# A change to a kernel

A Trainium2 kernel in raw Bass. Each change is traced through the code before it is run; then its result is given, and at the end why.

## The inputs

From the reference program:

~~~python
D_MODEL = 1024
BATCH = 1
SEQ = 512
DEPTH = 4
N_MIXERS = 3
N_A = (DEPTH + 2) // 3
N_B = (DEPTH + 1) // 3
N_C = DEPTH // 3
D_RNN = 1280
A_HEADS = 16
A_HEAD_DIM = D_RNN // A_HEADS
A_CONV = 4
LRU_C = 8.0
D_SGU = D_MODEL
SGU_CHUNK = 128
SGU_GROUPS = 8
SGU_GROUP_DIM = D_SGU // SGU_GROUPS
D_CONV = D_MODEL
C_CONV = 3
D_FF = 4 * D_MODEL
EPS = 1e-6
DEPTH_2 = 1
HEAD_DIM = 64
RWKV_HEADS = 16
RWKV_DIM = RWKV_HEADS * HEAD_DIM
DECAY_LORA = 64
AAA_LORA = 64
GATE_LORA = 160
GN_EPS = HEAD_DIM * 1e-5
RWKV_IN = 3 * RWKV_DIM + DECAY_LORA + AAA_LORA + GATE_LORA
DIL_GROUPS = ((128, 1), (512, 4), (2048, 16))
HEADS_PER_GROUP = 4
ATTN_HEADS = 3 * HEADS_PER_GROUP
ATTN_DIM = ATTN_HEADS * HEAD_DIM
ATTN_OUT_DIM = HEADS_PER_GROUP * HEAD_DIM
IN_SPLITS = (RWKV_DIM, RWKV_DIM, RWKV_DIM, DECAY_LORA, AAA_LORA, GATE_LORA,
             ATTN_DIM, ATTN_DIM, ATTN_DIM, D_MODEL, D_MODEL)
N_IN = RWKV_IN + 3 * ATTN_DIM + 2 * D_MODEL
MEM_LEN = 256
XATTN_HEADS = 4
def setup_inputs(seed=0):
    out = dict(first_inputs(seed))
    for name, value in second_inputs(seed + 1).items():
        if name != "x":
            out[name + "_2"] = value
    return out
def setup_inputs(seed=0):
    import zlib
    import numpy as np
    out = dict(_drawn_inputs(seed))
    spreads = {}
    factors = {'a_gate_a_b': 3.317,
     'norm_mix_g_2': 4.253,
     'a0_2': 4.094,
     'gn_w_2': 8.0,
     'gn_b_2': 8.0,
     'norm_x_g_2': 8.0,
     'norm_mem_g_2': 8.0,
     'norm_ffn_g_2': 11.236,
     'norm_final_g_2': 7.452}
    for name, (base, spread) in spreads.items():
        noise = np.random.default_rng([zlib.crc32(name.encode()), seed]).standard_normal(out[name].shape)
        drawn = base * np.exp(spread * noise) if base else spread * noise
        out[name] = __import__('jax').numpy.asarray(drawn.astype(out[name].dtype))
    for name, factor in factors.items():
        out[name] = (out[name] * factor).astype(out[name].dtype)
    return out
~~~

## The kernel

This version passes the check below. Parts that the changes do not touch are left out, as marked.

~~~python
import math
from contextlib import ExitStack
import concourse.bass as bass
from concourse import mybir
ALU = mybir.AluOpType
ACT = mybir.ActivationFunctionType
AX = mybir.AxisListType
F32 = mybir.dt.float32
F32R = mybir.dt.float32r
P = 128
T = 512
D = 1024
ND = D // P
# ... lines 14 to 20 left out
CH = 64
NC = T // CH
# ... lines 23 to 28 left out
    def __init__(self, name, w, groups, upg, kb, col, row0=0, rhs="x", kind="plain", period=None, swap=False,
                 n=T, only1=False, hook=False):
        self.name, self.w, self.groups, self.upg, self.kb, self.col, self.row0 = name, w, groups, upg, kb, col, row0
        self.rhs, self.kind, self.period, self.swap, self.n, self.only1, self.hook = rhs, kind, period, swap, n, only1, hook
class At:
    def __init__(self, st, i, c, half):
        self.j, self.st, self.c, self.i, self.half_i = i + c, st, c, i, half
    def unit(self, s):
        return self.i * self.st.upg + (self.st.u0 + self.c * self.st.upg + s)
    def slot(self, s):
# ... lines 39 to 60 left out
def build(nc, a, out):
# ... lines 62 to 80 left out
    xh = pers("xh", [P, ND, T], F32R)
    xl = pers("xl", [P, ND, T], F32R)
    ident = pers("ident", [P, P])
    ones = pers("ones", [P, P])
    headones = pers("headones", [P, P])
    rs = pers("rs", [P, T])
    acc = pers("acc", [P, T])
    tmp = pers("tmp", [P, 2, T + 8])
    hf = pers("hf", [P, 2, T])
    sq = hf
# ... lines 91 to 141 left out
    AR = at("AR", 0, [P, NC, NH2, 2, CH])
    BT = at("BT", 32, [P, NC, NH2, CH])
    KT = at("KT", 48, [P, NC, NH2, CH])
    VT = at("VT", 64, [P, NH2, T])
# ... lines 146 to 148 left out
    PCt = at("PC", 94, [P, NC, NH2])
# ... lines 150 to 182 left out
    ps = [ctx.enter_context(nc.psum_tensor(f"ps{i}", [P, T], F32)) for i in range(8)]
    x_spill = nc.dram_tensor("x_spill", [P, ND, T], F32).ap()
    gate_spill = nc.dram_tensor("gate_spill", [16, P, T], F32).ap()
    bonus_spill = nc.dram_tensor("bonus_spill", [ND, P, T], F32).ap()
# ... lines 187 to 191 left out
    evac = sem("tiles_evacuated")
    acted = sem("tiles_acted")
    pooled = sem("pool_done")
    squared = sem("squares_ready")
# ... lines 196 to 200 left out
    def s(name):
        if name not in S:
            S[name] = sem(name)
        return S[name]
    stages = {}
# ... lines 206 to 208 left out
        st = Stage(name, *args, **kw)
        st.u0, st.g0, st.a0, st.q0, st.t0, st.n0 = (count[k] for k in "ugaqtn")
        st.norm = (count["q"], count["n"] - 1)
        back = {"x": ND, "h": 16, "y": 5 * st.upg if st.upg == 2 else ND + 2 * (name == "merge"), "m": None}[st.rhs]
        st.need0 = count["t"] - back if (st.hook or st.rhs in "hy") and back else None
        st.s0 = 8 * count["n"]
        st.nosplit = name in ("l3_mlp_down1", "ffn_down1")
        st.loop = st.kind in ("relu", "resid", "fin", "gelu", "sigm", "scale", "gelusq")
# ... lines 217 to 227 left out
        stages[name] = st
# ... lines 229 to 231 left out
        stages[name] = (count["t"], count["a"])
# ... lines 233 to 236 left out
        stages[name] = (count["q"], count["n"], count["a"], count["t"])
# ... lines 238 to 242 left out
    G_MIX, G_MLP, G_FIN, G_B, G_MIX2, G_X, G_MEM, G_FFN, G_FIN2 = 0, 32, 64, 72, 80, 88, 96, 104, 112
# ... lines 244 to 250 left out
        kind, j = l % 3, l // 3
# ... lines 252 to 293 left out
    def weights(st, j, su):
        if st.kind == "merge":
            return (a["p_rwkv_2"][0], 0, 8, j // 2 * 256) if j % 2 == 0 else (a["p_attn_2"][0], 0, 2, j // 2 * 256)
        return st.w, st.row0 + su * st.kb, st.kb, st.col(j)
    srcs = {"x": (xh, xl), "h": (hh, hl), "y": (yh, yl), "m": (mh, ml)}
    def sp_stage(sp, st):
        def body(p, first):
            for su in range(st.upg):
# ... lines 302 to 304 left out
                sp.dma_start(raw[:, p.slot(su), 0:kb], src).then_inc(landed[p.slot(su)], 16)
        run_groups(sp, st, body)
    def act_split(act, p, su):
        act.wait_ge(landed[p.slot(su)], p.turn(su) * 16 + 16)
        act.wait_ge(units, p.unit(su) + 1)
        nc.scalar.activation(wh[:, p.slot(su)], raw[:, p.slot(su)], ACT.Copy).then_inc(upper, 1)
    def dve_split(dve, p, su):
        dve.wait_ge(upper, p.unit(su) + 1)
        nc.vector.tensor_tensor(wl[:, p.slot(su)], raw[:, p.slot(su)], wh[:, p.slot(su)],
# ... lines 314 to 319 left out
    def pe_stage(pe, st):
        ops = srcs[st.rhs]
        need = (lambda k: st.need0 + k + 1) if st.need0 is not None else None
        def body(p, first):
            banks = [ps[2 * p.pair()], ps[2 * p.pair() + 1]]
            pe.wait_ge(evac, p.group() * 2 + 2)
            for su in range(st.upg):
                slot = p.slot(su)
                kb = st.kb if st.kind != "merge" else (8, 2)[p.c % 2]
                pe.wait_ge(lower, p.unit(su) + 3)
                k0 = su * kb
                terms = ((wh, 0), (wh, 1), (wl, 0))
# ... lines 332 to 345 stand in the diff
                mts = (1,) if st.kind == "lora" and p.c == 1 else (0, 1)
                for k in range(kb):
                    kk = k0 + k
                    if st.kind == "merge" and p.c % 2:
                        kk = ND + k
                    if need and (p.c < 1 or st.kind == "merge"):
# ... lines 352 to 357 stand in the diff
                                                    ops[oi][:, kk, 0:st.n],
                                                    start=k == 0 and su == 0 and n_ == 0,
                                                    stop=k == kb - 1 and su == st.upg - 1 and n_ == 2)
                last.then_inc(units, 1)
            if first:
# ... lines 363 to 370 stand in the diff
        pe.wait_ge(pooled, n[0])
        nc.tensor.matmul(ps[4][:], ones[:], acc[:], start=True, stop=True).then_inc(ssum, 1)
    def act_norm(act, n):
        act.wait_ge(ssum, n[1] + 1)
        nc.scalar.activation(sd[:, 0], ps[4][:], ACT.Sqrt, scale=1.0 / D, bias=small[:, 0:1]).then_inc(rooted, 1)
    def dve_norm(dve, n):
        dve.wait_ge(rooted, n[1] + 1)
        link(nc.vector.reciprocal(rs[:], sd[:, 0]))
    links = [0]
    def link(ins):
        links[0] += 1
        ins.then_inc(chain, 1)
        nc.vector.wait_ge(chain, links[0])
    def col(k, c):
# ... lines 385 to 390 stand in the diff
        def body(p, first):
            split_next(act_split, act, p, st)
            if first:
                act_norm(act, st.norm)
            if custom:
                custom(p)
            for mt in range(2):
                t = p.j * 2 + mt
                if custom or st.kind in ("scale", "resid", "conv4", "tok", "memk", "memv"):
                    continue
                act.wait_ge(evac, p.group() * 2 + 5 + mt)
                if st.kind in ("fin", "gelusq"):
                    act.wait_ge(pooled, p.i * 2 + (st.q0 + 2 * p.c + mt))
                act.wait_ge(evac, 1)
                if st.kind == "relu":
                    nc.scalar.activation(hh[:, bass.ds(t, 1)], tmp[:, mt:mt + 1, 0:T], ACT.Square).then_inc(acted, 1)
                elif st.kind == "fin":
                    if not st.nosplit:
                        nc.scalar.activation(xh[:, bass.ds(t, 1)], x[:, bass.ds(t, 1)], ACT.Copy,
                                             scale=gaincol(st, t)).then_inc(acted, 1)
                    nc.scalar.activation(sq[:, mt:mt + 1], x[:, bass.ds(t, 1)], ACT.Square).then_inc(squared, 1)
                elif st.kind == "gelusq":
                    nc.scalar.activation(dest[:, bass.ds(t, 1)], tmp[:, mt:mt + 1, 0:T], fn).then_inc(acted, 1)
                    act.wait_ge(acted, p.i * 2 + (st.a0 + 2 * p.c + mt + 3))
                    nc.scalar.activation(sq[:, mt:mt + 1], dest[:, bass.ds(t, 1)], ACT.Square).then_inc(squared, 1)
                elif st.kind in ("gelu", "sigm"):
                    nc.scalar.activation(dest[:, bass.ds(t, 1)], tmp[:, mt:mt + 1, 0:T], fn).then_inc(acted, 1)
        run_groups(act, st, body)
    def pool_stage(pool, st):
        if st.kind not in ("relu", "fin", "gelusq"):
            return
        if st.kind in ("fin", "gelusq"):
            pool_norm_start(pool, st.n0)
        def body(p, first):
            for mt in range(2):
                if st.kind == "relu":
                    pool.wait_ge(evac, p.group() * 2 + 5 + mt)
                    nc.gpsimd.tensor_tensor(hf[:, mt], tmp[:, mt, 0:T], tmp[:, mt, 0:T], ALU.mult).then_inc(pooled, 1)
                else:
                    pool.wait_ge(squared, p.i * 2 + (st.s0 + 2 * p.c + mt + 1))
                    pool.wait_ge(pooled, p.i * 2 + (st.q0 + 2 * p.c + mt + 1))
                    nc.gpsimd.tensor_tensor(acc[:], acc[:], sq[:, mt], ALU.add).then_inc(pooled, 1)
# ... lines 433 to 437 left out
    def dve_stage(dve, st, dest=None, custom=None, early=None):
        def body(p, first):
            split_next(dve_split, dve, p, st)
            if first:
                dve_norm(dve, st.norm)
# ... lines 443 to 446 left out
            t0 = p.j * 2
            if custom:
                custom(p, b)
            elif st.kind == "relu":
                for mt in range(2):
                    nc.vector.scalar_tensor_tensor(out=tmp[:, mt, 0:T], in0=ps[b + mt][:], scalar=0.0, in1=rs[:],
                                                   op0=ALU.max, op1=ALU.mult).then_inc(evac, 1)
                for mt in range(2):
                    dve.wait_ge(acted, p.i * 2 + (st.a0 + 2 * p.c + mt + 3))
                    dve.wait_ge(pooled, p.i * 2 + (st.q0 + 2 * p.c + mt + 1))
                    t = t0 + mt
                    nc.vector.tensor_tensor(hl[:, bass.ds(t, 1)], hf[:, mt:mt + 1], hh[:, bass.ds(t, 1)],
                                            ALU.subtract).then_inc(split, 1)
            elif st.kind in ("resid", "fin"):
                for mt in range(2):
                    xt = x[:, bass.ds(t0 + mt, 1)]
                    nc.vector.tensor_tensor(xt, xt, ps[b + mt][:].rearrange("p (a n) -> p a n", a=1),
                                            ALU.add).then_inc(evac, 1)
                if st.kind == "fin" and not st.nosplit:
                    for mt in range(2):
                        t = t0 + mt
                        dve.wait_ge(acted, p.i * 2 + (st.a0 + 2 * p.c + mt + 3))
                        nc.vector.scalar_tensor_tensor(out=xl[:, bass.ds(t, 1)], in0=x[:, bass.ds(t, 1)],
                                                       scalar=gaincol(st, t), in1=xh[:, bass.ds(t, 1)],
                                                       op0=ALU.mult, op1=ALU.subtract).then_inc(split, 1)
            elif st.kind in ("gelu", "sigm", "gelusq", "spill"):
# ... lines 473 to 482 stand in the diff
                                            ps[b + mt][:].rearrange("p (a n) -> p a n", a=1),
                                            rs[:].rearrange("p (a n) -> p a n", a=1), ALU.mult).then_inc(evac, 1)
# ... lines 485 to 495 left out
    GAB, GXB, LAM, CCONV, W0C, A0C, KKC, KAC = 0, 20, 40, 60, 84, 92, 100, 108
# ... lines 497 to 512 left out
    def pool_init(pool):
        pool.sem_inc(lower, 2)
        pool.sem_inc(units, 2)
        pool.sem_inc(evac, 4)
        pool.sem_inc(acted, 2)
        made = s("constants_made")
        nc.gpsimd.memset(ident[:], 0.0).then_inc(made, 1)
        nc.gpsimd.memset(ones[:], 1.0).then_inc(made, 1)
# ... lines 521 to 531 left out
        pool_squares(pool, stages["init"])
    def pool_squares(pool, norm):
        q0, n = norm[0], norm[1]
        pool_norm_start(pool, n)
        for t in range(ND):
            pool.wait_ge(squared, 8 * n + t + 1)
            pool.wait_ge(pooled, q0 + t + 1)
            nc.gpsimd.tensor_tensor(acc[:], acc[:], sq[:, t % 2], ALU.add).then_inc(pooled, 1)
    def pe_init(pe):
# ... lines 541 to 547 left out
        for t in range(ND):
            if t >= 3:
                pe.wait_ge(s("x_set"), t - 2)
# ... lines 551 to 568 stand in the diff
            nc.vector.tensor_copy(prm[i][:, 0:n_rows[i]], ps[7][:, i * P:i * P + n_rows[i]]).then_inc(s("prm_ready"), 1)
        dve.wait_ge(s("prm_ready"), 4)
        nc.vector.tensor_scalar(omu[:, 0:27], prm[3][:, MU:MU + 27], -1.0, 1.0, ALU.mult, ALU.add)
        for t in range(ND):
# ... lines 573 to 583 stand in the diff
        lam = prm[2][:, LAM:LAM + 20]
        lab, e, z, z2, q = (small[:, 4:24], small[:, 24:44], small[:, 44:64], c8[:, 0], c8[:, 1])
# ... lines 586 to 590 left out
        link(nc.vector.reciprocal(z, z))
# ... lines 592 to 599 left out
        link(nc.vector.scalar_tensor_tensor(out=q, in0=q, scalar=2.0, in1=z, op0=ALU.mult, op1=ALU.add))
# ... lines 601 to 613 left out
    def act_upper(act, name, t, f, src=None, to=None):
        act.wait_ge(s(name + "_y"), src if src is not None else t + 1)
        nc.scalar.activation((yh if to is None else to)[:, t], f, ACT.Copy).then_inc(acted, 1)
    def dve_lower_y(dve, name, t, f):
        dve.wait_ge(acted, stages[name][1] + t + 3)
# ... lines 619 to 633 left out
    def dve_conv4(l):
        n, j = f"l{l}", l // 3
        def custom(p, b):
# ... lines 637 to 639 left out
            for mt in range(2):
                t = 2 * p.j + mt
                w = lambda k: col(1, CONVW + (j * 4 + k) * NR + t)
                nc.vector.tensor_tensor(xpad[:, mt, 3:3 + T], ps[b + mt][:], rs[:], ALU.mult).then_inc(evac, 1)
                nc.vector.wait_ge(evac, p.group() * 2 + 5 + mt)
# ... lines 645 to 666 left out
    def act_a(act, l):
        n, j = f"l{l}", l // 3
        for t0 in range(0, NR, 2):
            for t in (t0, t0 + 1):
                act.wait_ge(s("a_band"), done(l) + t + 1)
                b = 4 + 2 * (t % 2)
                nc.scalar.activation(ra[:, t], ps[b][:], ACT.Sigmoid, bias=col(2, GAB + j * NR + t)).then_inc(s("a_gates"), 1)
                nc.scalar.activation(ig[:, t], ps[b + 1][:], ACT.Sigmoid, bias=col(2, GXB + j * NR + t)).then_inc(s("a_gates"), 1)
            if t0 == 0:
                act.wait_ge(s("c8_ready"), 1)
            for t in (t0, t0 + 1):
# ... lines 678 to 680 left out
                nc.scalar.activation(ra[:, t], ra[:, t], ACT.Exp, scale=c8[:, 0, k:k + 1]).then_inc(s("a_exp"), 1)
        for t in range(NR):
            act.wait_ge(s("a_var"), done(l) + t + 1)
            nc.scalar.activation(th[:, t], th[:, t], ACT.Sqrt).then_inc(s("a_root"), 1)
# ... lines 685 to 695 left out
    def act_gate(l):
        n = f"l{l}"
        def custom(p):
            for mt in range(2):
                t = 2 * p.j + mt
                nc.scalar.wait_ge(evac, p.group() * 2 + 5 + mt)
                nc.scalar.activation(ga[:, t], tmp[:, mt, 0:T], ACT.Gelu_apprx_tanh).then_inc(s("a_gelu"), 1)
# ... lines 703 to 709 left out
    def dve_gate(l):
# ... lines 711 to 719 left out
        def custom(p, b):
            j = p.j
            for mt in range(2):
                if j:
                    nc.vector.wait_ge(s("a_gelu"), done(l) + 2 * j - 1 + mt)
                nc.vector.tensor_tensor(tmp[:, mt, 0:T], ps[b + mt][:], rs[:], ALU.mult).then_inc(evac, 1)
# ... lines 726 to 777 left out
    def dve_b(dve, norm):
# ... lines 779 to 783 left out
        dve.wait_ge(acted, stages["l1_u"].a0 + 10)
# ... lines 785 to 794 left out
    def dve_conv3(p, b):
        which, t0 = p.j % 3, p.j // 3 * 2
# ... lines 797 to 799 left out
        for mt in range(2):
            t = t0 + mt
            w = lambda k: col(2, CCONV + k * 8 + t)
            if which == 0:
                nc.vector.tensor_tensor(gcs[:, mt], ps[b + mt][:], rs[:], ALU.mult).then_inc(evac, 1)
            elif which == 1:
                nc.vector.tensor_tensor(tmp[:, mt, 0:T], ps[b + mt][:], rs[:], ALU.mult).then_inc(evac, 1)
                nc.vector.wait_ge(evac, p.group() * 2 + 5 + mt)
                link(nc.vector.tensor_tensor(pc[:, mt, 2:2 + T], tmp[:, mt, 0:T], gcs[:, mt], ALU.mult))
# ... lines 809 to 812 left out
            else:
                nc.vector.tensor_tensor(tmp[:, mt, 0:T], ps[b + mt][:], rs[:], ALU.mult).then_inc(evac, 1)
                nc.vector.wait_ge(evac, p.group() * 2 + 5 + mt)
                nc.vector.tensor_tensor(cv[:, mt], cv[:, mt], tmp[:, mt, 0:T], ALU.mult).then_inc(s("l2_y"), 1)
# ... lines 817 to 842 left out
    MIDPREV = (stages["mid"][0], stages["mid"][1] - 1)
    def dve_mid(dve):
        dve_norm(dve, MIDPREV)
        for t in range(ND):
# ... lines 847 to 854 stand in the diff
                                          rscol[:, tt:tt + 1], None, ALU.mult)
            if tt % 2:
                ins.then_inc(evac, 1)
        dve_attn_scores(nc.vector, after_group(G["v"], p.c))
# ... lines 859 to 865 stand in the diff
        dve.wait_ge(s("rs_turned"), 1)
        nc.vector.tensor_copy(rscol[:, 0:4], ps[5][:, 0:4]).then_inc(s("rs_copied"), 1)
# ... lines 868 to 873 left out
    def pe_attn_slot(pe, k):
        if 0 <= k < NCOMBO:
# ... lines 876 to 878 left out
            if k == 0:
                pe.wait_ge(evac, (stages["k"].g0 + 3) * 2 + 4)
# ... lines 881 to 898 left out
        if 0 <= k - 2 < NCOMBO:
            n = k - 2
            h, i = combos[n]
            if n == 0:
                pe.wait_ge(evac, (stages["v"].g0 + 3) * 2 + 4)
# ... lines 904 to 930 left out
    def dve_attn_probs(dve, k):
        if 0 <= k - 2 < NCOMBO:
# ... lines 933 to 936 left out
            nc.vector.tensor_copy(by4(ya[lo, h // 2])[:, :, i], ps[7][lo, 256 + k % 2 * P:384 + k % 2 * P])\
                .then_inc(s("at_copied"), 1)
        if 0 <= k < NCOMBO:
            r = k % 3
            dve.wait_ge(s("at_exp"), k + 1)
            link(nc.vector.reciprocal(den[:, 3 + r:4 + r], den[:, r:r + 1]))
            nc.vector.tensor_scalar(sc[:, r], sc[:, r], den[:, 3 + r:4 + r], None, ALU.mult).then_inc(s("at_probs"), 1)
    def act_attn_slot(act, k):
        if 0 <= k < NCOMBO:
            r = k % 3
            act.wait_ge(s("at_max"), k + 1)
            act.activation(sc[:, r], sc[:, r], ACT.Exp, scale=0.125,
                           bias=stat[:, 3 + r:4 + r], accum_out=den[:, r:r + 1]).then_inc(s("at_exp"), 1)
        if 0 <= k - 1 < NCOMBO:
# ... lines 951 to 954 left out
            act.activation(pt[:, n % 2, 0:4], ps[6][:].rearrange("p (a n) -> p a n", n=P), ACT.Copy)
            if n:
                act.wait_ge(s("at_pv"), n)
            act.activation(pt[:, n % 2, 4:6], ps[7][:, 0:256].rearrange("p (a n) -> p a n", n=P), ACT.Copy).then_inc(s("at_pt"), 1)
# ... lines 959 to 968 left out
    def act_gates(p):
        act = nc.scalar
# ... lines 971 to 978 stand in the diff
            act.activation(tmp[:, mt, 0:T], tmp[:, mt, 0:T], ACT.Sigmoid).then_inc(acted, 1)
            act.wait_ge(acted, p.st.a0 + t + 3)
            act.dma_start(gate_spill[p.st.first + t], tmp[:, mt, 0:T]).then_inc(s(f"gate_stored{mt}"), 16)
        act_attn_slot(act, k)
    def dve_gates(p, b):
        for mt in range(2):
# ... lines 985 to 991 stand in the diff
            nc.scalar.wait_ge(evac, p.group() * 2 + 5 + mt)
# ... lines 993 to 999 stand in the diff
            nc.vector.scalar_tensor_tensor(out=d, in0=tmp[:, mt, 0:T], scalar=col(3, MU + m), in1=d,
                                           op0=ALU.mult, op1=ALU.add).then_inc(s(done), 1)
    def dve_lora(p, b):
        if p.j == 0:
# ... lines 1004 to 1006 left out
            for mt in range(2):
                nc.vector.wait_ge(s(f"gate_stored{mt}"), 96)
                link(nc.vector.memset(tmp[:, mt, 0:1], 0.0))
            shift_start(p, b, (0, 1))
            shift_end(0, (0, 1), (24, 25), (wda[:], gd[:, 0]), "lora_shifted")
        else:
            nc.vector.memset(small[:, 44:45], 0.0).then_inc(evac, 1)
# ... lines 1014 to 1019 stand in the diff
            shift_scale(p, (0, 1), (24, 25), (wda[:], gd[:, 0]))
# ... lines 1021 to 1028 left out
    PT = [[rt[:, 0], rt[:, 1], rt[:, 2], rt[:, 3], rt[:, 4]], [rt[:, 5], rt[:, 6], rt[:, 7], hf[:, 0], hf[:, 1]]]
    rmask = acc
    def c3(t_):
        return t_.rearrange("p (c n) -> p c n", c=NC)
    def rkv_dests(c):
        which, jj = c % 3, c // 3
        qs = (2 * jj, 2 * jj + 1)
        return [(KT[:, :, q, :], AR[:, :, q, 1, :], c3(VT[:, q]))[which] for q in qs], [(8, 0, 16)[which] + q for q in qs]
    def pair_lora(pe, q):
        cs = slice(q * P, q * P + P)
        if q == 0:
            pe.wait_ge(s("lora_landed"), 32)
            pe.wait_ge(s("lora_ready"), 1)
        else:
            pe.wait_ge(s("pair_gates"), 2 * q)
        nc.tensor.matmul(ps[4][:], w2a2[0:64, cs], wda[0:64], start=True, stop=True)
        nc.tensor.matmul(ps[5][:], w2a2[64:P, cs], wda[64:P], start=True, stop=True).then_inc(s("pair_lora"), 1)
# ... lines 1046 to 1085 stand in the diff
        act.wait_ge(s("pair_cum"), q + 1)
        act.activation(t5, t2, ACT.Exp, scale=-LOG_DECAY).then_inc(s("pair_exp"), 1)
# ... lines 1088 to 1170 stand in the diff
        shift_start(p, b, (0, 1))
        for mt in range(2):
# ... lines 1173 to 1178 stand in the diff
        for mt in range(2):
            nc.scalar.wait_ge(evac, p.group() * 2 + 5 + mt)
            nc.scalar.activation(dests[mt], c3(tmp[:, mt, 1:T + 1]), ACT.Copy, scale=omu[:, mu[mt]:mu[mt] + 1])\
# ... lines 1182 to 1184 left out
    cols = lambda q: slice(q * CH, q * CH + CH)
# ... lines 1186 to 1202 left out
    def pool_tokens(pool):
        pool.wait_ge(s("rkv_done"), 1)
        plink(nc.gpsimd.iota(srci[0:64], pattern=[[0, CH]], base=0, channel_multiplier=1))
        plink(nc.gpsimd.iota(srci[64:P], pattern=[[0, CH]], base=0, channel_multiplier=1))
        nc.gpsimd.iota(tgti[:], pattern=[[1, CH]], base=0, channel_multiplier=0).then_inc(s("token_numbers"), 1)
# ... lines 1208 to 1226 left out
    def pe_turns(pe, c):
        tok = slice(c * CH, c * CH + CH)
# ... lines 1229 to 1233 left out
    def pe_products(pe, c, which, banks, done):
        both_halves(range(NH2), lambda h, q: mm(ps[banks[q // 4]][h, q % 4 * P:q % 4 * P + P], (BT, KT)[which][h, c, q],
                                                AR[h, c, q].rearrange("p a n -> p (a n)"), start=True, stop=True)).then_inc(s(done), 1)
    def pe_chunks(pe):
# ... lines 1238 to 1241 left out
        for c in range(NC):
# ... lines 1243 to 1287 left out
            for q in range(NH2):
                for h in HP:
                    mm(ps[OB][h, cols(q)], ST[h, q], AR[h, c, q, 1], start=True, stop=False)
# ... lines 1291 to 1299 left out
    def b3(bank, n_=CH):
# ... lines 1301 to 1303 left out
    def act_turns(act, c):
        for i_, dst in enumerate((Vt, Bt, Kt)):
            act.wait_ge(s("ck_turned"), 3 * c + i_ + 1)
            act.activation(dst[c % 2][:], b3(TURN[i_]), ACT.Copy).then_inc(s("ck_turned_copied"), 1)
    def act_chunks(act):
        act_turns(act, 0)
        for c in range(NC):
            for l in range(1, 6):
                for g in range(2):
                    act.wait_ge(s(f"ck_y{g}"), 5 * c + l)
                    act.activation(half(Yt, g), half(b3(YB[g]), g), ACT.Copy).then_inc(s(f"ck_y_copied{g}"), 1)
                if l in (2, 3):
                    act.wait_ge(s("ck_w0"), 2 * c + l - 1)
                    act.activation(half(W0, l - 2), half(b3(WB[l - 2]), l - 2), ACT.Copy).then_inc(s("ck_w0_copied"), 1)
            for g in range(2):
                act.wait_ge(s("ck_u"), 2 * c + g + 1)
                act.activation(half(U, g), half(b3(UB[g]), g), ACT.Copy).then_inc(s("ck_u_copied"), 1)
            act.wait_ge(s("ck_yout"), c + 1)
            act.activation(VT[:, :, c * CH:c * CH + CH], b3(OB), ACT.Copy).then_inc(s("ck_out"), 1)
            if c == 0:
                act.wait_ge(s("bonus_stored0"), 64)
                act.wait_ge(s("bonus_stored1"), 64)
            if c < NC - 1:
# ... lines 1327 to 1333 stand in the diff
        def masked(dst, banks):
            for g in range(2):
# ... lines 1336 to 1375 left out
    def pe_heads(pe):
        pe.wait_ge(s("g2_landed"), 32)
        def mean(q):
            if q >= 2:
                pe.wait_ge(s("hd_centred"), q - 1)
            mm(ps[(4, 7)[q % 2]][:], headones[:], VT[:, q], start=True, stop=True).then_inc(s("hd_mean"), 1)
# ... lines 1382 to 1394 left out
    def act_heads(act):
        def root(q):
            act.wait_ge(s("hd_centred"), q + 1)
            act.activation(gns[:, 2], VT[:, q], ACT.Square).then_inc(s("hd_squared"), 1)
# ... lines 1399 to 1401 left out
            act.activation(gns[:, q % 2], ps[5][:], ACT.Sqrt, scale=1.0 / 64, bias=small[:, 1:2]).then_inc(s("hd_root"), 1)
# ... lines 1403 to 1407 left out
        for h in range(2):
            act.activation(yh[:, ND + h], ya[:, h], ACT.Copy).then_inc(acted, 1)
    def dve_heads(dve):
# ... lines 1411 to 1415 left out
        for q in range(ND):
# ... lines 1417 to 1425 left out
            nc.vector.tensor_tensor(VT[:, q], VT[:, q], ps[6][:], ALU.mult).then_inc(s("ysplit_y"), 1)
# ... lines 1427 to 1429 left out
        dve.wait_ge(split, stages["ysplit"][0] + ND)
        for h in range(2):
            dve_lower_y(dve, "ysplit", ND + h, ya[:, h])
    def pool_heads(pool):
# ... lines 1434 to 1439 left out
        for q in range(ND):
            if q >= 2:
                pool.wait_ge(s("ysplit_y"), q - 1)
            pool.dma_start(bon[:, q % 2], bonus_spill[q]).then_inc(s(f"bonus_back{q % 2}"), 16)
# ... lines 1444 to 1451 left out
    def dve_merge(p, b):
# ... lines 1453 to 1455 left out
        for mt in range(2):
            t = p.j // 2 * 2 + mt
            if p.j % 2 == 0:
                dve.tensor_tensor(mg[:, t], ps[b + mt][:], gl[:, t], ALU.mult).then_inc(evac, 1)
# ... lines 1460 to 1510 left out
    def dve_kv(p, b):
# ... lines 1512 to 1514 left out
        for mt in range(2):
            nc.vector.tensor_copy(kvs[:, n_ % 2, mt], ps[b + mt][:, 0:MEM]).then_inc(evac, 1)
        dve_attn_scores(nc.vector, after_group(p.st, p.c))
    def pool_kv(pool):
        for n_ in range(8):
            st, j = (stages["memk"], n_) if n_ < 4 else (stages["memv"], n_ - 4)
            pool.wait_ge(evac, (st.g0 + j) * 2 + 6)
            to = kv_spill[:, 2 * j:2 * j + 2] if n_ < 4 else kv_spill[:, 8:16].rearrange("p (t j) n -> p t j n", t=2)[:, :, j]
            pool.dma_start(to, kvs[:, n_ % 2]).then_inc(s(f"kv_stored{n_ % 2}"), 16)
    def pe_cross(pe):
        pe.wait_ge(evac, (stages["wq"].g0 + 4) * 2 + 4)
# ... lines 1526 to 1556 left out
    def act_cross(act):
        for n in range(17):
# ... lines 1559 to 1562 left out
            if n and n % 4 == 0:
# ... lines 1564 to 1567 left out
                for t in range(2):
                    act.activation(ptx[:, t], ps[6 + t][:], ACT.Copy).then_inc(s("cx_pt"), 1)
        for t in range(ND):
            act.wait_ge(s("cx_y"), t + 1)
            act.activation(yh[:, t], qx[:, t], ACT.Copy).then_inc(acted, 1)
    def dve_cross(dve):
# ... lines 1574 to 1593 left out
        for t in range(ND):
            dve.wait_ge(acted, stages["xsplit"][1] + t + 3)
# ... lines 1596 to 1606 left out
    def pool_second(pool):
        pool_squares(pool, G["mid"])
# ... lines 1609 to 1616 left out
    def pe_second(pe):
# ... lines 1618 to 1627 left out
        pe_stage(pe, G["rkv"])
        pe_stage(pe, G["gates2"])
# ... lines 1630 to 1636 left out
        for h in range(2):
            pe_stage(pe, G[f"ffn_up{h}"])
# ... lines 1639 to 1645 stand in the diff
        act_mem(act)
        act_stage(act, G["v"], custom=act_after(G["v"]))
# ... lines 1648 to 1651 left out
        act_stage(act, G["rkv"], custom=act_rkv)
        act_stage(act, G["gates2"], custom=act_gates)
# ... lines 1654 to 1664 left out
    def dve_second(dve):
# ... lines 1666 to 1675 left out
        dve_stage(dve, G["memv"], custom=dve_kv, early=dve_before(G["memv"]))
        dve_stage(dve, G["gates"], custom=dve_gates, early=dve_before(G["gates"]))
# ... lines 1678 to 1684 stand in the diff
        dve_stage(dve, G["merge"], custom=dve_merge)
        dve_msplit(dve)
# ... lines 1687 to 1705 left out
    def dve_final(dve):
        dve_norm(dve, final_norm)
        for t in range(ND):
            nc.vector.scalar_tensor_tensor(out=fo[:, t], in0=x[:, t], scalar=col(0, G_OUT + t), in1=rs[:],
                                           op0=ALU.mult, op1=ALU.mult).then_inc(s("out_scaled"), 1)
    def act_final(act):
        act_norm(act, final_norm)
        for n_ in range(8):
            act.wait_ge(s("out_turned"), n_ + 1)
            nc.scalar.activation(xtok[:, n_ // 2, n_ % 2 * T:n_ % 2 * T + T], ps[4 + n_ % 4][:], ACT.Copy).then_inc(s("out_copied"), 1)
# ... lines 1716 to 1722 left out
    G = stages
# ... lines 1724 to 1730 left out
        for st in order:
# ... lines 1732 to 1846 left out
~~~

## The check

Each version is built for the chip and then run in the instruction-level simulator with its race detector on. The run must end, and the outputs must be finite and agree with the reference within bounds. A version can fail by a data race, a semaphore race, a deadlock, NaN or inf, wrong values, a read of memory that it has not written, or a refusal by the build. The simulator fills memory that was never written with NaN and refuses most reads of bytes that still belong to an earlier tile.

## Change 1, to the kernel above

~~~diff
--- before.py
+++ after.py
@@ -332,14 +332,13 @@
                 if st.swap:
                     nt = 4 if st.rhs == "x" else 2
                     for tt in range(nt):
-                        tok = lambda t: t.rearrange("p (m c) -> p c m", c=4)[:, tt] if st.rhs == "x" else t[:, tt * P:tt * P + P]
                         bank = banks[tt // (nt // 2)]
                         o = bank[:, tt % (nt // 2) * 256:tt % (nt // 2) * 256 + 256]
                         for k in range(kb):
                             if need and tt == 0 and p.c == 0:
                                 pe.wait_ge(split, need(k))
                             for n_, (wt, oi) in enumerate(terms):
-                                last = nc.tensor.matmul(o, tok(ops[oi][:, k]), wt[:, slot, k],
+                                last = nc.tensor.matmul(o, ops[oi][:, k, tt * P:tt * P + P], wt[:, slot, k],
                                                         start=k == 0 and n_ == 0, stop=k == kb - 1 and n_ == 2)
                     last.then_inc(units, 1)
                     continue
@@ -352,6 +351,10 @@
                         pe.wait_ge(split, need(kk))
                     if st.name == "gates" and k == 4:
                         pe_attn_slot(pe, 10 + 2 * p.c)
+                    if st.kind == "rkv" and k == 4:
+                        pe_pairs_within(pe, p.c)
+                    if st.name == "gates2" and k == 4:
+                        pe_pairs_within(pe, 12 + p.c)
                     for mt in mts:
                         for n_, (wt, oi) in enumerate(terms):
                             last = nc.tensor.matmul(banks[mt][:, 0:st.n], wt[:, slot, k, mt * P:mt * P + P],
@@ -363,8 +366,6 @@
                 pe_norm(pe, st.norm)
             if st.kind == "rkv":
                 pe_pairs(pe, p.c)
-            if st.name == "gates2":
-                pe_pairs(pe, 12 + p.c)
             pe_attn_slot(pe, after_group(st, p.c))
         run_groups(pe, st, body)
     def pe_norm(pe, n):
@@ -385,6 +386,8 @@
         return prm[k][:, c:c + 1]
     def by4(t):
         return t.rearrange("p (m c) -> p m c", c=4)
+    def in_classes(t):
+        return t.rearrange("p (c m) -> p m c", c=4)
     def gaincol(st, t):
         return prm[0][:, bass.ds(t + st.gain, 1)]
     def act_stage(act, st, dest=None, fn=None, custom=None):
@@ -473,10 +476,6 @@
                 for mt in range(2):
                     dve.wait_ge(acted, p.i * 2 + (st.a0 + 2 * p.c + mt + 1))
                     nc.vector.tensor_tensor(tmp[:, mt, 0:T], ps[b + mt][:], rs[:], ALU.mult).then_inc(evac, 1)
-            elif st.name in ("q", "k"):
-                for mt in range(2):
-                    nc.vector.tensor_tensor(dest[:, t0 + mt].rearrange("p (c m) -> p m c", c=4), by4(ps[b + mt][:]), by4(rs[:]),
-                                            ALU.mult).then_inc(evac, 1)
             elif st.kind == "scale":
                 for mt in range(2):
                     nc.vector.tensor_tensor(dest[:, bass.ds(t0 + mt, 1)],
@@ -551,18 +550,20 @@
             for c in range(4):
                 last = nc.tensor.transpose(ps[4 + t % 3][:, c * P:c * P + P], xtok[:, c, t * P:t * P + P], ident[:])
             last.then_inc(s("x_turned"), 1)
-    def act_resplit(act, norm, g, first):
+    def act_resplit(act, norm, g, first, place, take):
         q0, n, a0, _ = norm
         for t in range(ND):
             act.wait_ge(s("x_set"), first + t + 1)
-            nc.scalar.activation(xh[:, t], x[:, t], ACT.Copy, scale=col(0, g + t)).then_inc(acted, 1)
+            nc.scalar.activation(place(xh[:, t]), take(x[:, t]), ACT.Copy, scale=col(0, g + t)).then_inc(acted, 1)
             if q0 + t > 0:
                 act.wait_ge(pooled, q0 + t)
-            nc.scalar.activation(sq[:, t % 2], x[:, t], ACT.Square).then_inc(squared, 1)
-    def dve_lower(dve, norm, g, t):
+            nc.scalar.activation(place(sq[:, t % 2]), take(x[:, t]), ACT.Square).then_inc(squared, 1)
+    def dve_lower(dve, norm, g, t, place, take):
         dve.wait_ge(acted, norm[2] + t + 3)
-        nc.vector.scalar_tensor_tensor(out=xl[:, t], in0=x[:, t], scalar=col(0, g + t), in1=xh[:, t],
+        nc.vector.scalar_tensor_tensor(out=place(xl[:, t]), in0=take(x[:, t]), scalar=col(0, g + t), in1=place(xh[:, t]),
                                        op0=ALU.mult, op1=ALU.subtract).then_inc(split, 1)
+    def as_is(t):
+        return t
     def dve_init(dve):
         dve.wait_ge(s("rows_turned"), 1)
         for i in range(4):
@@ -573,11 +574,11 @@
             dve.wait_ge(s("x_turned"), t + 1)
             nc.vector.tensor_copy(x[:, t], ps[4 + t % 3][:]).then_inc(s("x_set"), 1)
             if t:
-                dve_lower(dve, stages["init"], G_MIX, t - 1)
-        dve_lower(dve, stages["init"], G_MIX, ND - 1)
+                dve_lower(dve, stages["init"], G_MIX, t - 1, as_is, as_is)
+        dve_lower(dve, stages["init"], G_MIX, ND - 1, as_is, as_is)
     def act_init(act):
         act.wait_ge(s("prm_ready"), 4)
-        act_resplit(act, stages["init"], G_MIX, 0)
+        act_resplit(act, stages["init"], G_MIX, 0, as_is, as_is)
         act.wait_ge(s("lambda_abs"), 1)
         nc.scalar.activation(small[:, 24:44], small[:, 4:24], ACT.Exp, scale=-1.0).then_inc(s("lambda_exp"), 1)
     def dve_softplus(dve):
@@ -847,8 +848,8 @@
             nc.vector.scalar_tensor_tensor(out=x[:, t], in0=x[:, t], scalar=col(0, G_FIN + t), in1=rs[:],
                                            op0=ALU.mult, op1=ALU.mult).then_inc(s("x_set"), 1)
             if t:
-                dve_lower(dve, stages["mid"], G_MIX2, t - 1)
-        dve_lower(dve, stages["mid"], G_MIX2, ND - 1)
+                dve_lower(dve, stages["mid"], G_MIX2, t - 1, in_classes, by4)
+        dve_lower(dve, stages["mid"], G_MIX2, ND - 1, in_classes, by4)
     def dve_tok(p, b):
         for tt in range(4):
             ins = nc.vector.tensor_scalar(vt[:, tt, p.j * 256:p.j * 256 + 256], ps[b + tt // 2][:, tt % 2 * 256:tt % 2 * 256 + 256],
@@ -859,7 +860,7 @@
     def pe_rscol(pe):
         pe.wait_ge(evac, stages["q"].g0 * 2 + 6)
         for tt in range(4):
-            last = nc.tensor.matmul(ps[5][:, tt:tt + 1], rs[0:1, :].rearrange("p (m c) -> p c m", c=4)[:, tt], ones[0:1, 0:1],
+            last = nc.tensor.matmul(ps[5][:, tt:tt + 1], rs[0:1, tt * P:tt * P + P], ones[0:1, 0:1],
                                     start=True, stop=True)
         last.then_inc(s("rs_turned"), 1)
     def dve_rscol(dve):
@@ -971,8 +972,6 @@
         k = after_group(p.st, p.c)
         if p.st.name == "gates":
             act_attn_slot(act, k - 1)
-        else:
-            act_pairs(act, 12 + p.c)
         for mt in range(2):
             t = p.j * 2 + mt
             act.wait_ge(evac, p.group() * 2 + 5 + mt)
@@ -985,7 +984,9 @@
             n_ = p.st.first // 2 + p.j
             if n_:
                 nc.vector.wait_ge(s(f"gate_stored{mt}"), 16 * n_)
-            nc.vector.tensor_tensor(tmp[:, mt, 0:T], ps[b + mt][:], rs[:], ALU.mult).then_inc(evac, 1)
+            nc.vector.tensor_tensor(by4(tmp[:, mt, 0:T]), in_classes(ps[b + mt][:]), in_classes(rs[:]), ALU.mult).then_inc(evac, 1)
+        if p.st.name == "gates2":
+            dve_late(nc.vector, 12 + p.c)
         dve_attn_scores(nc.vector, after_group(p.st, p.c))
     def shift_scale(p, mts, mu, dests):
         for mt, m, d in zip(mts, mu, dests):
@@ -993,7 +994,7 @@
             nc.scalar.activation(d, tmp[:, mt, 1:T + 1], ACT.Copy, scale=omu[:, m:m + 1]).then_inc(s("shift_scaled"), 1)
     def shift_start(p, b, mts):
         for mt in mts:
-            nc.vector.tensor_tensor(tmp[:, mt, 1:T + 1], ps[b + mt][:], rs[:], ALU.mult).then_inc(evac, 1)
+            nc.vector.tensor_tensor(by4(tmp[:, mt, 1:T + 1]), in_classes(ps[b + mt][:]), in_classes(rs[:]), ALU.mult).then_inc(evac, 1)
     def shift_end(n0, mts, mu, dests, done):
         for e, (mt, m, d) in enumerate(zip(mts, mu, dests)):
             nc.vector.wait_ge(s("shift_scaled"), n0 + e + 1)
@@ -1014,6 +1015,8 @@
             nc.vector.wait_ge(s("lora_shifted"), 2)
             shift_start(p, b, (1,))
             shift_end(2, (1,), (26,), (gd[:, 1],), "lora_shifted")
+            link(nc.vector.memset(rmask[:], 1.0))
+            link(nc.vector.memset(c3(rmask[:])[:, :, 0:1], 0.0))
     def act_lora(p):
         act = nc.scalar
         if p.j == 0:
@@ -1046,40 +1049,44 @@
     def pair_sum(pe, q):
         pe.wait_ge(s("pair_kk"), q + 1)
         if q:
-            pe.wait_ge(s("pair_root"), q)
+            pe.wait_ge(s("pair_max"), q)
         nc.tensor.matmul(ps[6][:], headones[:], PT[q % 2][4], start=True, stop=True).then_inc(s("pair_sum"), 1)
     def pair_bonus(pe, q):
         pe.wait_ge(s("pair_rk"), q + 1)
         if q:
             pe.wait_ge(s("pair_bonus"), q)
         nc.tensor.matmul(ps[7][:], headones[:], PT[q % 2][0], start=True, stop=True).then_inc(s("pair_rksum"), 1)
-    def pe_pairs(pe, c):
+    def pe_pairs_within(pe, c):
         jj, w = c // 3, c % 3
         if w == 0:
             if jj:
                 pair_bonus(pe, 2 * jj - 2)
-            if jj < 4:
-                pair_lora(pe, 2 * jj)
+            else:
+                pair_lora(pe, 0)
+        elif w == 1 and jj:
+            pair_bonus(pe, 2 * jj - 1)
+        elif w == 2:
+            pair_sum(pe, 2 * jj + 1)
+    def pe_pairs(pe, c):
+        jj, w = c // 3, c % 3
+        if w == 0:
+            pair_lora(pe, 2 * jj + 1)
         elif w == 1:
-            if jj:
-                pair_bonus(pe, 2 * jj - 1)
-            if jj < 4:
-                pair_sum(pe, 2 * jj)
-                pair_lora(pe, 2 * jj + 1)
-        else:
-            pair_sum(pe, 2 * jj + 1)
+            pair_sum(pe, 2 * jj)
+        elif jj < 3:
+            pair_lora(pe, 2 * jj + 2)
     def act_gates_of(act, q):
         t1, t4 = PT[q % 2][0], PT[q % 2][2]
         act.wait_ge(s("pair_lora"), q + 1)
         if q >= 2:
-            act.wait_ge(s(f"bonus_stored{q % 2}"), 16 * (q // 2))
-            act.wait_ge(s("pair_pooled"), 3 * q - 3)
+            act.wait_ge(s("pair_rksum"), q - 1)
+            act.wait_ge(s("pair_pooled"), 5 * q - 5)
         act.activation(t1, ps[4][:], ACT.Sigmoid, bias=col(2, W0C + q)).then_inc(s("pair_gates"), 1)
         act.activation(t4, ps[5][:], ACT.Sigmoid, bias=col(2, A0C + q)).then_inc(s("pair_gates"), 1)
     def act_square(act, q):
         act.wait_ge(s("k_shifted"), q + 1)
         if q >= 2:
-            act.wait_ge(s("pair_rk"), q - 1)
+            act.wait_ge(s(f"bonus_stored{q % 2}"), 16 * (q // 2))
         act.activation(c3(PT[q % 2][4]), KT[:, :, q, :], ACT.Square, scale=col(2, KKC + q)).then_inc(s("pair_kk"), 1)
     def act_decay(act, q):
         t2, t5 = PT[q % 2][1], PT[q % 2][3]
@@ -1088,83 +1095,92 @@
         act.wait_ge(s("pair_exp"), 2 * q + 1)
         act.activation(t2, t2, ACT.Exp, scale=LOG_DECAY).then_inc(s("pair_exp"), 1)
     def act_root(act, q):
-        act.wait_ge(s("pair_sum"), q + 1)
-        act.activation(PT[q % 2][4], ps[6][:], ACT.Sqrt).then_inc(s("pair_root"), 1)
+        t6 = PT[q % 2][4]
+        act.wait_ge(s("pair_max"), q + 1)
+        act.activation(t6, t6, ACT.Ln).then_inc(s("pair_root"), 1)
+        act.wait_ge(s("pair_root"), 2 * q + 1)
+        act.activation(t6, t6, ACT.Exp, scale=-0.5).then_inc(s("pair_root"), 1)
     def act_pairs(act, c):
         jj, w = c // 3, c % 3
-        if w == 1 and jj < 4:
+        if w == 0:
             act_gates_of(act, 2 * jj)
+            act_decay(act, 2 * jj)
+        elif w == 1:
+            act_gates_of(act, 2 * jj + 1)
             act_square(act, 2 * jj)
-        elif w == 2:
-            act_gates_of(act, 2 * jj + 1)
+            act_decay(act, 2 * jj + 1)
+        else:
             act_square(act, 2 * jj + 1)
-            act_decay(act, 2 * jj)
             act_root(act, 2 * jj)
-        elif w == 0 and jj:
-            act_decay(act, 2 * jj - 1)
-            act_root(act, 2 * jj - 1)
+            act_root(act, 2 * jj + 1)
     def dve_cum(dve, q):
         t1, t2 = PT[q % 2][0], PT[q % 2][1]
         dve.wait_ge(s("pair_gates"), 2 * q + 1)
         if q >= 2:
-            dve.wait_ge(s("pair_pooled"), 3 * q - 3)
+            dve.wait_ge(s("pair_pooled"), 5 * q - 5)
         nc.vector.tensor_tensor_scan(t2, rmask[:], t1, 0.0, ALU.mult, ALU.add).then_inc(s("pair_cum"), 1)
+    def dve_max(dve, q):
+        dve.wait_ge(s("pair_sum"), q + 1)
+        nc.vector.tensor_scalar(PT[q % 2][4], ps[6][:], 1e-24, None, ALU.max).then_inc(s("pair_max"), 1)
     def dve_keys(dve, q):
         t1, t2, t4, t5, t6 = PT[q % 2]
         r, k = AR[:, :, q, 1, :], KT[:, :, q, :]
-        dve.wait_ge(s("pair_root"), q + 1)
+        dve.wait_ge(s("k_shifted"), q + 1)
+        dve.wait_ge(s("pair_root"), 2 * q + 2)
+        link(nc.vector.scalar_tensor_tensor(out=c3(t6), in0=k, scalar=col(2, KKC + q), in1=c3(t6), op0=ALU.mult, op1=ALU.mult))
+        dve.wait_ge(s("pair_gates"), 2 * q + 2)
         dve.wait_ge(s("pair_cum"), q + 1)
-        link(nc.vector.tensor_scalar(t1, t6, 1e-12, None, ALU.max))
-        link(nc.vector.reciprocal(t1, t1))
-        dve.wait_ge(s("k_shifted"), q + 1)
-        link(nc.vector.scalar_tensor_tensor(out=c3(t6), in0=k, scalar=col(2, KKC + q), in1=c3(t1), op0=ALU.mult, op1=ALU.mult))
-        dve.wait_ge(s("pair_gates"), 2 * q + 2)
         nc.vector.tensor_tensor(t1, t6, t4, ALU.mult).then_inc(s("pair_ka"), 1)
         dve.wait_ge(s("pair_exp"), 2 * q + 2)
         nc.vector.scalar_tensor_tensor(out=AR[:, :, q, 0, 1:CH], in0=c3(t6)[:, :, 1:CH], scalar=-1.0, in1=c3(t5)[:, :, 0:CH - 1],
                                        op0=ALU.mult, op1=ALU.mult)
-        nc.vector.tensor_scalar(AR[:, :, q, 0, 0:1], c3(t6)[:, :, 0:1], -1.0, None, ALU.mult)
-        nc.vector.tensor_copy(PCt[:, :, q:q + 1], c3(t5)[:, :, CH - 1:CH])
         link(nc.vector.tensor_scalar(t4, t4, -1.0, col(2, KAC + q), ALU.add, ALU.mult))
         link(nc.vector.scalar_tensor_tensor(out=c3(t4), in0=c3(t4), scalar=1.0, in1=k, op0=ALU.add, op1=ALU.mult))
         dve.wait_ge(s("r_shifted"), q + 1)
-        dve.wait_ge(s("pair_pooled"), 3 * q + 1)
+        dve.wait_ge(s("pair_pooled"), 5 * q + 1)
         nc.vector.scalar_tensor_tensor(out=c3(t1), in0=r, scalar=col(3, RKC + q), in1=c3(t4), op0=ALU.mult, op1=ALU.mult)\
             .then_inc(s("pair_rk"), 1)
     def dve_bonus(dve, q):
         dve.wait_ge(s("pair_rksum"), q + 1)
         dve.wait_ge(s("v_shifted"), q + 1)
-        nc.vector.tensor_tensor(PT[q % 2][0], ps[7][:], VT[:, q], ALU.mult).then_inc(s("pair_bonus"), 1)
+        dve.wait_ge(s("pair_pooled"), 5 * q + 3)
+        nc.vector.tensor_tensor(PT[q % 2][4], ps[7][:], VT[:, q], ALU.mult).then_inc(s("pair_bonus"), 1)
     def dve_pairs(dve, c):
         jj, w = c // 3, c % 3
-        if w == 2:
-            if jj:
-                dve_bonus(dve, 2 * jj - 1)
+        if w == 0:
             if jj < 4:
                 dve_cum(dve, 2 * jj)
-        elif w == 0 and jj:
-            dve_keys(dve, 2 * jj - 2)
-            dve_cum(dve, 2 * jj - 1)
-        elif w == 1 and jj:
-            dve_bonus(dve, 2 * jj - 2)
-            dve_keys(dve, 2 * jj - 1)
+            if jj:
+                dve_keys(dve, 2 * jj - 1)
+        elif w == 1 and jj < 4:
+            dve_cum(dve, 2 * jj + 1)
+        elif w == 2:
+            dve_max(dve, 2 * jj)
+            dve_keys(dve, 2 * jj)
+            dve_max(dve, 2 * jj + 1)
+    def dve_late(dve, c):
+        jj, w = c // 3, c % 3
+        if w < 2 and jj:
+            dve_bonus(dve, 2 * jj - 2 + w)
     def pool_pairs(pool):
         for q in range(ND):
             t1, t2, t4, t5, t6 = PT[q % 2]
             pool.wait_ge(s("pair_ka"), q + 1)
             pool.wait_ge(s("pair_exp"), 2 * q + 2)
             nc.gpsimd.tensor_tensor(BT[:, :, q, :], c3(t1), c3(t2), ALU.mult).then_inc(s("pair_pooled"), 1)
+            nc.gpsimd.tensor_scalar(AR[:, :, q, 0, 0:1], c3(t6)[:, :, 0:1], -1.0, None, ALU.mult).then_inc(s("pair_pooled"), 1)
+            nc.gpsimd.tensor_copy(PCt[:, :, q:q + 1], c3(t5)[:, :, CH - 1:CH]).then_inc(s("pair_pooled"), 1)
             pool.wait_ge(s("pair_rk"), q + 1)
             nc.gpsimd.tensor_tensor(AR[:, :, q, 1, :], AR[:, :, q, 1, :], c3(t5), ALU.mult).then_inc(s("pair_pooled"), 1)
             nc.gpsimd.tensor_tensor(KT[:, :, q, :], c3(t4), c3(t2), ALU.mult).then_inc(s("pair_pooled"), 1)
-            pool.wait_ge(s("pair_bonus"), q + 1)
-            pool.dma_start(bonus_spill[q], PT[q % 2][0]).then_inc(s(f"bonus_stored{q % 2}"), 16)
+            if q % 2:
+                for e in (q - 1, q):
+                    pool.wait_ge(s("pair_bonus"), e + 1)
+                    pool.dma_start(bonus_spill[e], PT[e % 2][4]).then_inc(s(f"bonus_stored{e % 2}"), 16)
     def dve_rkv(p, b):
         dests, mu = rkv_dests(p.j)
         which, jj = p.j % 3, p.j // 3
         if p.j == 0:
-            link(nc.vector.memset(rmask[:], 1.0))
-            link(nc.vector.memset(c3(rmask[:])[:, :, 0:1], 0.0))
             nc.vector.wait_ge(s("lora_shifted"), 3)
         else:
             nc.vector.wait_ge(s(("k_shifted", "r_shifted", "v_shifted")[(p.j - 1) % 3]), 2 * ((p.j - 1) // 3) + 2)
@@ -1173,6 +1189,7 @@
             nc.vector.wait_ge(s("shift_scaled"), 3 + 2 * p.j + mt + 1)
             nc.vector.scalar_tensor_tensor(out=dests[mt], in0=c3(tmp[:, mt, 0:T]), scalar=col(3, MU + mu[mt]), in1=dests[mt],
                                            op0=ALU.mult, op1=ALU.add).then_inc(s(("k_shifted", "r_shifted", "v_shifted")[which]), 1)
+        dve_late(nc.vector, p.j)
     def act_rkv(p):
         act_pairs(nc.scalar, p.j)
         dests, mu = rkv_dests(p.j)
@@ -1327,7 +1344,7 @@
                 act_turns(act, c + 1)
     def dve_chunks(dve):
         dve_chunk_masks(dve)
-        dve.wait_ge(s("pair_pooled"), 3 * ND)
+        dve.wait_ge(s("pair_pooled"), 5 * ND)
         nc.vector.memset(small[:, 44:45], 0.0).then_inc(s("chunk_masks"), 1)
         bc = lambda m, n_: m.unsqueeze(1).to_broadcast([P, n_, CH])
         pair = mk[:, 0:2].unsqueeze(1).to_broadcast([P, 4, 2, CH])
@@ -1639,7 +1656,7 @@
             pe_stage(pe, G[f"ffn_down{h}"])
     def act_second(act):
         act_norm(act, MIDPREV)
-        act_resplit(act, G["mid"], G_MIX2, ND)
+        act_resplit(act, G["mid"], G_MIX2, ND, in_classes, by4)
         act_mem_norm(act)
         act_stage(act, G["q"])
         act_stage(act, G["k"])
@@ -1678,7 +1695,6 @@
         dve_stage(dve, G["lora"], custom=dve_lora)
         dve_stage(dve, G["rkv"], custom=dve_rkv, early=lambda p: dve_pairs(dve, p.j))
         dve_stage(dve, G["gates2"], custom=dve_gates, early=lambda p: dve_pairs(dve, 12 + p.j))
-        dve_pairs(dve, 14)
         nc.vector.memset(small[:, 45:46], 0.0).then_inc(s("rkv_done"), 1)
         dve_chunks(dve)
         dve_heads(dve)
~~~

### Trace

1. Inventory, in the diff's order.
- `pe_stage` swap branch: the stationary slice becomes `tt * P:tt * P + P`.
- `k == 4` hooks call `pe_pairs_within(pe, p.c)` (rkv) and `pe_pairs_within(pe, 12 + p.c)` (gates2); the end-of-group call for gates2 goes.
- `in_classes` is new, and the q/k branch of `dve_stage` goes.
- `act_resplit` and `dve_lower` take `place`, `take`; `init` passes `as_is`, `mid` passes `in_classes, by4`.
- `pe_rscol` reads `rs` contiguously; `dve_gates` and `shift_start` un-permute.
- `rmask` memsets move from `dve_rkv` to `dve_lora`.
- Pair work: PE/ACT/DVE schedule, new `pair_max`, `pair_root` twice per q, `pair_pooled` five per q, bonus moved from `PT[..][0]` to `PT[..][4]`, two more Pool ops, `dve_late`.
- `dve_chunks` waits `5 * ND`; `dve_pairs(dve, 14)` goes.

2. Layout. Token t = 4m+c. `by4` views natural data as [m, c]; `in_classes` views position c*128+m as [m, c]. `xh`, `sq` and `xl` in `mid` are thus stored by class, and `x` stays natural. `acc` adds the placed squares, so `rs` comes out by class too. Token 5 (m=1, c=1) is at 129 in both.

3. Does any reader still assume natural order? q/k: formerly natural PSUM was written by class; `ps * rs` is now already by class. v: `tok` picked class tt, now columns tt*128..+127, the same tokens. `pe_rscol` matches. gates, gates2, lora and rkv write `by4(tmp)` from `in_classes(ps)`, `in_classes(rs)`, so tmp is natural, in lora and rkv before the one-column shift, and there this write leaves tmp[0] untouched. `dve_mid` multiplies natural `x` by the `rs` of `MIDPREV`, natural as before. memk/memv read `mh`. The layout is consistent.

4. Do q and k reach a valid branch? It follows if their kind is "scale"; the stage table is left out. The act body skips that kind, and the scale branch issues one `evac` per mt as the removed one did. The strided views have two free dims, legal for DVE and ACT.

5. PE order in rkv. c=0: lora(0) within, lora(1) at end. c=1: sum(0) at end. c=2: sum(1) within, lora(2). c=3: bonus(0), lora(3). c=4: bonus(1), sum(2). c=5: sum(3), lora(4). c=11: sum(7) within, nothing after (jj=3). c=12: bonus(6); c=13: bonus(7). Would c=14 ask for sum(9)? gates fills six groups (`gate_stored` 96) of eight, so gates2 has two. The inner hook runs once if rkv has one unit per group, which kb=8 for D=1024 gives.

6. First trips. ACT c=0: gates(0) waits `pair_lora` 1, given inside PE's group 0. DVE early 0: cum(0) waits `pair_gates` 1. decay(0) waits `pair_cum` 1. `rmask` is ready: both memsets are linked in `dve_lora` j=1. lora(1) waits `pair_gates` 2, met. c=1: gates(1), square(0) with `k_shifted` 1 from DVE c=0, decay(1) with `pair_cum` 2. sum(0) sees `pair_kk` 1.

7. c=2, the tight one. DVE: max(0) on `pair_sum` 1, keys(0) on `pair_root` 2, max(1) on `pair_sum` 2. ACT: square(1), root(0), root(1). PE at k=4: `pair_kk` 2, `pair_max` 1. Is there a cycle? square(1) precedes root(0); root(0) needs only max(0); root(1) needs max(1), which follows keys(0), which needs root(0). PE needs no split from this body, since weights of c=2 were split in body 1. No cycle.

8. Inside keys(0): t1 is overwritten after `pair_pooled` 1 (Pool's BT read). Pool's column-zero and PC ops read t6 and t5; dve_bonus overwrites t6 only after `5q+3`. `r_shifted` 1 came at c=1. The chained t6 and t4 writes are linked. Pool's AR column 0 and DVE's columns 1..63 are disjoint bytes. Pool's five ops per q write disjoint bytes and only read the t buffers, so they need no order among themselves.

9. Reuse at q=2 (c=3). gates(2) overwrites t1 and t4: waits `pair_rksum` 1 (PE read of t1) and `pair_pooled` 5 (all five of q=0). cum(2) waits 5 for t2. PE bonus(0) needs `pair_rk` 1 from DVE early 2, not early 3, so the wait of gates(2) on it resolves. DVE then does keys(1): `pair_root` 4 exists, `pair_pooled` 6 is Pool's first op of q=1.

10. Bonus. bonus(0) runs in late(3); Pool stores it after q=1's five ops, so square(2) in ACT c=4 sees `bonus_stored0` 16 without bonus(1). PE bonus(1) at c=4 needs `pair_bonus` 1, met; ps[7] is then read by late(4). square(3) at c=5 waits `bonus_stored1` 16, given after late(4). Only one DMA per semaphore is outstanding at each such wait: DMA(2) follows bonus(2), which comes after square(2).

11. Last trips. keys(6) in early 11, keys(7) in early 12, bonus(6) in late 12, bonus(7) in late 13. PE bonus(7) wants `pair_rk` 8 and `pair_bonus` 7: both precede. Total `pair_pooled` is 40 = `5 * ND`; PCt is now a Pool write covered by it. Bonus semaphores reach 64 each.

12. Numerics. exp(-0.5 ln(max(s,1e-24))) equals 1/max(sqrt(s),1e-12); 1e-24 is a normal fp32. `dve_max` reads ps[6] and the next sum waits `pair_max` q. Ln and Exp share a table set according to the Trainium skill's ScalarE activation page.

13. Banks. The inner matmuls use 4 to 7 while groups use 0 to 3, so no accumulation group shares a bank. sum(0) stays at c=1's end; lora(0) is earlier by half a group, still behind all attention slots issued up to lora on PE and behind `lora_ready`.

14. Does the moved DMA source open a hole? The last stores read rt[:,4] and hf[:,1] instead of rt[:,0] and rt[:,5]; ACT waits for 64 only late in chunk 0. Which chunk buffers lie over those bytes is in left-out lines, so an early overlay write cannot be shown or excluded.

15. Weighing. The counts, reuse waits and layout close on the printed lines. The riskiest new access is the bonus in `PT[..][4]`; within the pair loop it is closed by `act.wait_ge(s(f"bonus_stored{q % 2}"), 16 * (q // 2))`, and past the loop its cover depends on the unseen overlay. The forecast is a pass, with a data race as the main alternative.

Verdict before the run: it passes the check (chance of passing: 69 in 100).

### Result

The version passed the check.

## Why change 1 passed

A near version produced NaN or inf:

~~~text
NonfiniteError: rt_112 has 59487 nonfinite elements, 90.76995849609375%
~~~

From that version to this one:

~~~diff
--- before.py
+++ after.py
@@ -1016,4 +1016,6 @@
             shift_start(p, b, (1,))
             shift_end(2, (1,), (26,), (gd[:, 1],), "lora_shifted")
+            link(nc.vector.memset(rmask[:], 1.0))
+            link(nc.vector.memset(c3(rmask[:])[:, :, 0:1], 0.0))
     def act_lora(p):
         act = nc.scalar
@@ -1180,6 +1182,4 @@
         which, jj = p.j % 3, p.j // 3
         if p.j == 0:
-            link(nc.vector.memset(rmask[:], 1.0))
-            link(nc.vector.memset(c3(rmask[:])[:, :, 0:1], 0.0))
             nc.vector.wait_ge(s("lora_shifted"), 3)
         else:
~~~

The place most easily broken is the first read of `rmask`, which is `acc`. The change moves `dve_cum(dve, 0)` from `w == 2` to `w == 0`. It therefore runs through `early=lambda p: dve_pairs(dve, p.j)` in group 0, ahead of `custom`, `dve_rkv` (the order of the two calls is in left-out lines). `link(nc.vector.memset(rmask[:], 1.0))` and the zeroing of each chunk's first column now stand at the end of `dve_lora`, j = 1. DVE issues them, and waits on them, before the rkv stage begins.

The near version kept both memsets in `dve_rkv` under `if p.j == 0:`, after that scan. `tensor_tensor_scan(t2, rmask[:], t1, 0.0, ALU.mult, ALU.add)` then multiplied its running state by what `acc` still held, likely sums of squares, with no zero at chunk starts. The message counts 59487 of 65536 = 128 × 512 elements nonfinite. The 6049 finite ones are about 47 per partition, which fits a product that overflows along the row. That `rt_112` is the scan's output `rt[:, 1]` is likely; the message names no instruction.

The deciding rule comes from the code: the mask must be written before its first read in DVE order.

The trace in hindsight. Step 6 decided it: "`rmask` is ready: both memsets are linked in `dve_lora` j=1", ahead of cum(0). It did not say that the old place would now be too late.

Step 2's "Token 5 (m=1, c=1) is at 129 in both" holds for the stores by class, the split operands and `rs`: through `in_classes` it is at 128+1 = 129. In natural data such as `x`, read through `by4`, it is at 4·1+1 = 5. The layout conclusion stands.

Steps 4, 7, 13 and 14 leaned on left-out lines: the q/k kind, `split_next`, the end of the attention slots and the chunk overlay. The pass settles these for the simulator, including the late stores from `PT[e % 2][4]`; nothing was run on a chip. The other counts, such as 5 · 8 = 40 and 4 · 16 = 64, recount correctly.

To carry over. When a software-pipelined step moves to an earlier group or into an `early` hook, check that every constant or mask it reads is written before that point, above all one that reuses a buffer whose old contents are valid finite data.
